# A change to a kernel

A Trainium2 kernel in Tile for eight cores. Each change is traced through the code before it is run; then its result is given, and at the end why.

## The inputs

From the reference program:

~~~python
D_MODEL = 1024
BATCH = 1
SEQ = 2048
DEPTH = 1
D_MIX = D_MODEL
D_CONV = D_MIX // 2
CONV_GROUPS = 8
CONV_WIDTH = 3
D_DELTA = D_MIX - D_CONV
DN_HEADS = 4
DN_HEAD_DIM = D_DELTA // DN_HEADS
DN_CONV_WIDTH = 4
DN_CHUNK = 64
N_GROUPS = 4
EXPERTS_PER_GROUP = 8
N_EXPERTS = N_GROUPS * EXPERTS_PER_GROUP
TOP_K = 2
D_EXPERT = D_MODEL // 4
MOE_BLOCK = 128
LN_EPS = 1e-5
RMS_EPS = 1e-6
DEEP_ALPHA = (2 * DEPTH) ** 0.25
DEEP_BETA = (8 * DEPTH) ** -0.25
IN_SPLITS = [D_CONV, D_CONV, D_CONV, 3 * D_DELTA, D_DELTA, DN_HEADS, DN_HEADS]
D_IN = sum(IN_SPLITS)
kernel_name = "hymba_conv_gdn_hiermoe_deepnorm_adaln"
_drawn_inputs = setup_float32
def setup_float32(seed: int = 0) -> dict:
    key = jax.random.key(0)
    ks = jax.random.split(key, 24)
    f32 = jnp.float32
    nrm = lambda k, shape, s: jax.random.normal(k, shape, f32) * s
    dt = jnp.exp(jax.random.uniform(ks[10], (DEPTH, DN_HEADS), f32, math.log(1e-3), math.log(1e-1)))
    return {
        "x": nrm(ks[0], (BATCH, SEQ, D_MODEL), 1.0),
        "c": nrm(ks[1], (BATCH, D_MODEL), 1.0),
        "w_ada": nrm(ks[2], (DEPTH, D_MODEL, 6 * D_MODEL), D_MODEL ** -0.5),
        "b_ada": nrm(ks[3], (DEPTH, 6 * D_MODEL), 0.01),
        "w_in": nrm(ks[4], (DEPTH, D_MODEL, D_IN), D_MODEL ** -0.5),
        "conv_w": nrm(ks[5], (DEPTH, CONV_WIDTH, D_CONV), CONV_WIDTH ** -0.5),
        "conv_norm_w": 1.0 + nrm(ks[6], (DEPTH, D_CONV), 0.01),
        "dn_conv_w": nrm(ks[7], (DEPTH, DN_CONV_WIDTH, 3 * D_DELTA), DN_CONV_WIDTH ** -0.5),
        "dn_A_log": jnp.log(jax.random.uniform(ks[8], (DEPTH, DN_HEADS), f32, 1.0, 16.0)),
        "dn_dt_bias": dt + jnp.log(-jnp.expm1(-dt)),
        "dn_norm_w": 1.0 + nrm(ks[9], (DEPTH, DN_HEAD_DIM), 0.01),
        "w_out": nrm(ks[11], (DEPTH, D_MIX, D_MODEL), D_MIX ** -0.5 * DEEP_BETA),
        "ln1_g": 1.0 + nrm(ks[12], (DEPTH, D_MODEL), 0.01),
        "ln1_b": nrm(ks[13], (DEPTH, D_MODEL), 0.01),
        "w_grp": nrm(ks[14], (DEPTH, D_MODEL, N_GROUPS), D_MODEL ** -0.5),
        "b_grp": nrm(ks[15], (DEPTH, N_GROUPS), 0.01),
        "w_exp": nrm(ks[16], (DEPTH, D_MODEL, N_EXPERTS), D_MODEL ** -0.5),
        "b_exp": nrm(ks[17], (DEPTH, N_EXPERTS), 0.01),
        "w_gate": nrm(ks[18], (DEPTH, N_EXPERTS, D_MODEL, D_EXPERT), D_MODEL ** -0.5),
        "w_up": nrm(ks[19], (DEPTH, N_EXPERTS, D_MODEL, D_EXPERT), D_MODEL ** -0.5),
        "w_down": nrm(ks[20], (DEPTH, N_EXPERTS, D_EXPERT, D_MODEL), D_EXPERT ** -0.5 * DEEP_BETA),
        "ln2_g": 1.0 + nrm(ks[21], (DEPTH, D_MODEL), 0.01),
        "ln2_b": nrm(ks[22], (DEPTH, D_MODEL), 0.01),
    }
def setup_float32(seed=0):
    import zlib
    import numpy as np
    out = dict(_drawn_inputs(seed))
    spreads = {}
    factors = {'b_ada': 3.171,
     'conv_norm_w': 8.0,
     'dn_norm_w': 8.0,
     'ln1_g': 3.837,
     'ln1_b': 3.66,
     'b_grp': 33.462,
     'b_exp': 8.0,
     'ln2_g': 30.684,
     'ln2_b': 31.103}
    for name, (base, spread) in spreads.items():
        noise = np.random.default_rng([zlib.crc32(name.encode()), seed]).standard_normal(out[name].shape)
        drawn = base * np.exp(spread * noise) if base else spread * noise
        out[name] = __import__('jax').numpy.asarray(drawn.astype(out[name].dtype))
    for name, factor in factors.items():
        out[name] = (out[name] * factor).astype(out[name].dtype)
    return out
def setup_inputs():
    return {k: jnp.asarray(v).astype(jnp.bfloat16) for k, v in setup_float32(0).items()}
~~~

## The kernel

This version passes the check below. Parts that the changes do not touch are left out, as marked.

~~~python
from contextlib import ExitStack
import numpy as np
from concourse import mybir
import concourse.bass as bass
from concourse.libnrt import CoreAddress, get_dma_mask_from_physical, logical_to_physical_core_id
F32, F16, BF, FR = mybir.dt.float32, mybir.dt.float16, mybir.dt.bfloat16, mybir.dt.float32r
ALU, ACT = mybir.AluOpType, mybir.ActivationFunctionType
G8 = [list(range(8))]
CAP = 48
ALPHA = 2.0 ** 0.25
LN_EPS, RMS_EPS = 1e-5, 1e-6
def input_shard_spec():
    return {}
def const_tables():
    i = np.arange(128)[:, None]
    j = np.arange(128)[None, :]
    t = [(i == j), (i <= j)]
    for lv in range(7):
        b = 1 << lv
        t.append(-1.0 * ((i // (2 * b) == j // (2 * b)) & ((i // b) % 2 == 1) & ((j // b) % 2 == 0)))
    t.append((i // 64 == j // 64) / 64.0)
    t.append((0 * i + j + 1)[:, :CAP])
    t.append(0 * i + 0 * j + 1.0)
    return np.concatenate([np.asarray(a, np.float32) for a in t], axis=1)
def kernel(tc, ins, outs):
# ... lines 26 to 29 left out
    c32 = nc.inline_tensor(np.ascontiguousarray(tab[:, :256]), name="c32tab")
    hmask = nc.inline_tensor(np.repeat((np.arange(8) > 0).astype(np.float32)[:, None], 128, 1), name="hmasktab")
    V, S, G, T = nc.vector, nc.scalar, nc.gpsimd, nc.tensor
    def mm(o, l, r, start=True, stop=True):
        return T.matmul(o, l, r, start=start, stop=stop)
    def rsqrt(o, i, eps, tmp, scale=1.0):
        S.activation(tmp, i, ACT.Ln, bias=eps, scale=scale)
        S.activation(o, tmp, ACT.Exp, scale=-0.5)
    def silu(o, p, th, pc):
        V.tensor_scalar(pc, p, -40.0, None, ALU.max)
        S.activation(th, pc, ACT.Exp, scale=-1.0)
        S.activation(th, th, ACT.Ln, bias=1.0)
        S.activation(th, th, ACT.Exp, scale=-1.0)
        V.tensor_tensor(o, th, pc, ALU.mult)
    top = ExitStack()
    with top:
        per = top.enter_context(tc.sbuf_pool(name="persist", bufs=1))
        S.preload_act_table_set("natural_log_exp_and_others")
        epst = per.tile([128, 3], F32, name="epst")
# ... lines 49 to 51 left out
        K16 = per.tile([128, 11 * 128 + CAP], F16, name="K16")
        K32 = per.tile([128, 256], F32, name="K32")
        ident, triu = K16[:, 0:128], K16[:, 128:256]
        blk64 = K16[:, 9 * 128:1280]
        ident32, triu32 = K32[:, 0:128], K32[:, 128:256]
        identb = per.tile([128, 128], BF, name="identb")
        ones32 = per.tile([128, 128], F32, name="ones32")
        onesb = per.tile([128, 128], FR, name="onesb")
        modT = per.tile([128, 8, 6], F32, name="modT")
        modT48 = modT[:].rearrange("p r i -> p (r i)")
        prm = per.tile([128, 128], F32, name="prm")
        prmB = per.tile([128, 37], F32, name="prmB")
        xt = per.tile([128, 2, 1024], BF, name="xt")
        wo16 = per.tile([128, 8, 1024], F16, name="wo16", tag="wo16")
        wt = [per.tile([128, 6144], BF, name=f"wt{g}", tag=f"wt{g}") for g in range(4)]
        wr = per.tile([128, 8, 36], BF, name="wr")
        yT = per.tile([128, 8, 256], F16, name="yT")
        psp = top.enter_context(tc.psum_pool(name="ps", bufs=1))
        pmx = []
        with tc.manual_schedule(engines={mybir.EngineType.SP, mybir.EngineType.PE, mybir.EngineType.Pool}), tc.sbuf_pool(name="ph1", bufs=1) as p1, tc.sbuf_pool(name="wk", bufs=2) as wk:
            cnt = [0, 0, 5]
            def ps(dt=F32, n=512):
                cnt[0] += 1
                if cnt[0] % cnt[2] == 4:
                    return psp.tile([128, n], dt, name="ps", tag="pq3", bufs=1)
                return psp.tile([128, n], dt, name="ps", tag="ps", bufs=4)
            def pf(dt=F32, n=512):
                cnt[1] += 1
                return psp.tile([128, n], dt, name="pf", tag=f"pq{cnt[1] % 3}", bufs=1)
            prow = p1.tile([128, 128], BF, name="prow")
            prowB = p1.tile([37, 128], BF, name="prowB")
            crow = p1.tile([8, 128], BF, name="crow")
            browA = p1.tile([2, 128], BF, name="browA")
            browB = p1.tile([4, 128], BF, name="browB")
            wadaA = p1.tile([128, 8, 256], BF, name="wadaA", tag="hT")
            wadaB = p1.tile([128, 8, 512], BF, name="wadaB", tag="vkuw")
            xh = p1.tile([3, 1024], BF, name="xh", tag="Lm")
            wz = p1.tile([128, 8, 520], BF, name="wz")
            alog = p1.tile([128, 2, 4], BF, name="alog")
            hm = p1.tile([128, 1], F32, name="hm")
            wiv = ins["w_in"][0].rearrange("(k p) n -> p k n", p=128)
            def wcol(col):
                if col >= 3072:
                    return wz, col - 3072
                g = (2, 3, 0, 1)[col // 768]
                return wt[g][:].rearrange("p (k n) -> p k n", k=8), col % 768
            def load_win(a, b):
                t, o = wcol(a)
                nc.sync.dma_start(out=t[:, :, o:o + b - a], in_=wiv[:, :, a:b])
# ... lines 101 to 119 left out
            V.tensor_copy(onesb[:], ones32[:])
            V.tensor_copy(identb[:], ident)
            pc = ps()
            cc16 = p1.tile([128, 8, 2], F16, name="cc16")
            cT, cl = cc16[:, :, 0], cc16[:, :, 1]
            cs = p1.tile([128, 2, 8], F32, name="cs")
            mm(pc[:, 0:8], crow[:], ident[0:8, 0:8])
            silu(cs[:, 0], pc[:, 0:8], cs[:, 0], cs[:, 1])
            V.tensor_copy(cT, cs[:, 0])
            V.tensor_tensor(cl, cs[:, 0], cT, ALU.subtract)
            def ada_cols(p, wada, brow, n, o):
                for i in range(n):
                    for kk in range(8):
                        mm(p[:, 3 * i:3 * i + 2], wada[:, kk, i * 128:(i + 1) * 128], cc16[:, kk, :], kk == 0, kk == 7)
                    mm(p[:, 3 * i + 2:3 * i + 3], brow[:], identb[0:n, i:i + 1])
                V.reduce_sum(o, p[:, 0:3 * n].rearrange("p (i t) -> p i t", t=3), axis=mybir.AxisListType.X)
            mymod = p1.tile([128, 6], F32, name="mymod")
            modA = per.tile([128, 8, 2], F32, name="modA")
            modB = per.tile([128, 8, 4], F32, name="modB")
# ... lines 139 to 145 left out
            gate = p1.tile([1, 4], F32, name="gate")
            nc.sync.dma_start(out=gate[:, 0:2], in_=modA[0:1, 0, :])
            load_win(2304, 2560)
            for i, nm in enumerate(("dn_A_log", "dn_dt_bias")):
                nc.sync.dma_start(out=alog[:, i, :], in_=ins[nm][0:1, :].to_broadcast([128, 4]))
            nc.sync.dma_start(out=wz[:], in_=wiv[:, :, 3072:3592])
            load_win(1536, 2048)
# ... lines 153 to 165 left out
            brb = p1.tile([1, 36], BF, name="brb")
# ... lines 167 to 174 left out
            diagc = p1.tile([128, 12, 128], BF, name="diagc")
            dgq, dgk, dgv = [p1.tile([128, 16, 128], BF, name=n, tag=n) for n in ("dgq", "dgk", "dgv")]
            def build(eng, d, col):
                if eng == 0:
                    G.tensor_scalar_mul(d, identb[:], prm[:, col:col + 1])
                elif eng == 1:
                    V.tensor_scalar(d, identb[:], prm[:, col:col + 1], None, ALU.mult)
                else:
                    S.activation(d, identb[:], ACT.Copy, scale=prm[:, col:col + 1])
            def builds(*ds):
                for d, m0, engs in ds:
                    for m in range(4):
                        for t in range(4):
                            build(engs[t % 2], d[:, t * 4 + m, :], 12 + t * 12 + m0 + m)
            builds((dgk, 4, (1, 2)), (dgv, 8, (0, 0)))
            for n in range(12):
                build(0, diagc[:, n, :], n)
            hT = p1.tile([128, 8, 260], F16, name="hT", tag="hT")
            s1p = p1.tile([128, 8], F32, name="s1p")
            V.tensor_scalar_add(s1p[:], modT48[:, 8:16], 1.0)
            pxh = ps(BF, 1024)
            for k in range(8):
                T.transpose(pxh[:, 4 * k:4 * k + 3], xh[:, k * 128:(k + 1) * 128], identb[0:3, 0:3])
            px = []
            for q in range(2):
                p = pf(BF, 1024)
                for k in range(4):
                    for c in range(2):
                        T.transpose(p[:, k * 256 + c * 128:k * 256 + c * 128 + 128], xt[:, c, (q * 4 + k) * 128:(q * 4 + k + 1) * 128], identb[:])
                px.append(p)
            hh = p1.tile([128, 8, 4], F32, name="hh")
            pxh_v = pxh[:, 0:32].rearrange("p (k t) -> p k t", t=4)[:, :, 0:3]
            V.tensor_tensor(hh[:, :, 0:3], pxh_v, s1p[:].unsqueeze(2).to_broadcast([128, 8, 3]), ALU.mult)
            V.tensor_tensor(hh[:, :, 0:3], hh[:, :, 0:3], modT48[:, 0:8].unsqueeze(2).to_broadcast([128, 8, 3]), ALU.add)
            V.tensor_scalar_mul(hT[:, :, 1:4], hh[:, :, 0:3], hm[:, 0:1])
            for k in range(8):
                src = px[k // 4][:, (k % 4) * 256:(k % 4) * 256 + 256]
                if k % 3 == 2:
                    S.activation(hT[:, k, 4:260], src, ACT.Identity, bias=modT48[:, k:k + 1], scale=s1p[:, k:k + 1])
                else:
                    V.tensor_scalar(hT[:, k, 4:260], src, s1p[:, k:k + 1], modT48[:, k:k + 1], ALU.mult, ALU.add)
            builds((dgq, 0, (1, 2)))
            def inproj(o, col):
                w, q = wcol(col)
                for k in range(8):
                    mm(o, w[:, k, q:q + 128], hT[:, k, 1:260], k == 0, k == 7)
            ba = p1.tile([128, 2, 8], F32, name="ba")
            def ba_mm():
                pba = ps()
                for c in range(2):
                    for k in range(8):
                        mm(pba[:, c * 8:c * 8 + 8], hT[:, k, 4 + c * 128:132 + c * 128], wz[:, k, 512:520], k == 0, k == 7)
                V.tensor_copy(ba[:], pba[:, 0:16].rearrange("p (c e) -> p c e", c=2))
            def sc(name, dt=F32):
                return p1.tile([128, 2, 4], dt, name=name)
            aexp = p1.tile([128, 4], F32, name="aexp")
            sa, sb_, sg, beta, gc, ge, egc, eend, ekend, scw = [sc(n) for n in ("sa", "sb_", "sg", "beta", "gc", "ge", "egc", "eend", "ekend", "scw")]
            eIe = p1.tile([128, 8], F32, name="eIe")
            lnb, ngc = sc("lnb"), sc("ngc")
            dtb = p1.tile([128, 4], F32, name="dtb")
            dec16 = p1.tile([128, 4, 2, 128], F16, name="dec16", tag="dec16")
            decT16 = p1.tile([128, 4, 2, 128], F16, name="decT16")
            erow = p1.tile([128, 4, 256], F16, name="erow")
            def gates1():
                V.tensor_copy(dtb[:], alog[:, 1, :])
                V.tensor_tensor(sa[:], ba[:, :, 4:8], dtb[:].unsqueeze(1).to_broadcast([128, 2, 4]), ALU.add)
                V.tensor_scalar(sb_[:], sa[:], -1.0, None, ALU.mult)
                V.tensor_tensor(sb_[:], sb_[:], sa[:], ALU.min)
                S.activation(sb_[:], sb_[:], ACT.Exp)
                S.activation(sb_[:], sb_[:], ACT.Ln, bias=1.0)
                S.activation(aexp[:], alog[:, 0, :], ACT.Exp)
                V.scalar_tensor_tensor(sg[:], sa[:], 0.0, sb_[:], ALU.max, ALU.add)
                V.scalar_tensor_tensor(sg[:], sg[:], -1.0, aexp[:].unsqueeze(1).to_broadcast([128, 2, 4]), ALU.mult, ALU.mult)
                V.tensor_scalar(lnb[:], ba[:, :, 0:4], -40.0, None, ALU.max)
                S.activation(lnb[:], lnb[:], ACT.Exp, scale=-1.0)
                S.activation(lnb[:], lnb[:], ACT.Ln, bias=1.0)
                S.activation(beta[:], lnb[:], ACT.Exp, scale=-1.0)
                V.tensor_scalar(lnb[:], lnb[:], -1.0, None, ALU.mult)
            def gates2():
                pg = ps()
# ... lines 255 to 262 left out
                V.tensor_copy(eIe[:].rearrange("p (h c) -> p c h", c=2), eend[:])
                V.tensor_scalar(ngc[:], gc[:], -1.0, None, ALU.mult)
                V.tensor_tensor(ekend[:], ge[:], gc[:], ALU.subtract)
                S.activation(ekend[:], ekend[:], ACT.Exp)
                V.tensor_tensor(scw[:], beta[:], egc[:], ALU.mult)
            def decay_rows(hp):
                pr = ps()
                for h2 in range(2):
                    for c in range(2):
                        mm(pr[:, (h2 * 2 + c) * 128:(h2 * 2 + c + 1) * 128], sg[:, c, hp * 2 + h2:hp * 2 + h2 + 1].to_broadcast([128, 128]), triu32)
                return pr
            def decays(hp):
                pr = decay_rows(hp)
                dec = wk.tile([128, 2, 2, 128], F32, name="dec", tag="th", bufs=5)
                for h2 in range(2):
                    for c in range(2):
                        V.tensor_scalar(dec[:, h2, c], pr[:, (h2 * 2 + c) * 128:(h2 * 2 + c + 1) * 128], gc[:, c, hp * 2 + h2:hp * 2 + h2 + 1], 0.0, ALU.subtract, ALU.max)
                for h2 in range(2):
                    for c in range(2):
                        S.activation(dec16[:, hp * 2 + h2, c], dec[:, h2, c], ACT.Exp, scale=-1.0, bias=lnb[:, c, hp * 2 + h2:hp * 2 + h2 + 1])
            def decays_t(hp):
                pr = decay_rows(hp)
                decT = wk.tile([128, 2, 2, 128], F32, name="decT", tag="th", bufs=5)
                for h2 in range(2):
                    for c in range(2):
                        V.tensor_scalar(decT[:, h2, c], pr[:, (h2 * 2 + c) * 128:(h2 * 2 + c + 1) * 128], gc[:, c, hp * 2 + h2:hp * 2 + h2 + 1], 0.0, ALU.subtract, ALU.min)
                sl = slice(hp * 2, hp * 2 + 2)
                S.activation(erow[:, sl].rearrange("p h t -> p (h t)"), pr[:], ACT.Exp)
                S.activation(decT16[:, sl], decT[:], ACT.Exp)
                G.tensor_tensor(decT16[:, sl].rearrange("p h c t -> p (h c) t"), decT16[:, sl].rearrange("p h c t -> p (h c) t"),
                                triu.unsqueeze(1).to_broadcast([128, 4, 128]), ALU.mult)
            raws = {}
            def proj(col0, hp):
                raw = wk.tile([128, 2, 260], F16, name="raw", bufs=4)
                for i in range(2):
                    p = ps()
                    inproj(p[:, 0:259], col0 + (hp * 2 + i) * 128)
                    S.copy(raw[:, i, 1:260], p[:, 0:259])
                raws[col0, hp] = raw
            def taps(col0, dg, dst, hp):
                raw = raws[col0, hp]
                pcv = ps()
                for i in range(2):
                    m = hp * 2 + i
                    for tap in range(4):
                        mm(pcv[:, i * 256:i * 256 + 256], dg[:, tap * 4 + m, :], raw[:, i, 1 + tap:257 + tap], tap == 0, tap == 3)
                th = wk.tile([128, 512], F32, name="th", tag="th", bufs=5)
                pc = wk.tile([128, 512], F32, name="pc", tag="th", bufs=5)
                silu(dst[:, hp * 2:hp * 2 + 2].rearrange("p h t -> p (h t)"), pcv[:], th[:], pc[:])
            qT = p1.tile([128, 4, 256], F16, name="qT")
            kT = p1.tile([128, 4, 256], F16, name="kT")
            vT = p1.tile([128, 4, 256], F16, name="vT")
            sqs = {}
            def l2sq(dst, hp):
                f = dst[:, hp * 2:hp * 2 + 2].rearrange("p h t -> p (h t)")
                sq = wk.tile([128, 512], FR, name="sq")
                V.tensor_tensor(sq[:], f, f, ALU.mult)
                sqs[hp] = sq
            def l2n(dst, hp, cst):
                f = dst[:, hp * 2:hp * 2 + 2].rearrange("p h t -> p (h t)")
                p = ps()
                mm(p[:], onesb[:], sqs[hp][:])
                rs = wk.tile([128, 512], F32, name="rs", tag="th", bufs=5)
                lt = wk.tile([128, 512], F32, name="lt", tag="th", bufs=5)
                rsqrt(rs[:], p[:], epst[:, 0:1], lt[:])
                V.scalar_tensor_tensor(f, f, cst, rs[:], ALU.mult, ALU.mult)
            Lm = p1.tile([128, 4, 2, 128], F16, name="Lm", tag="Lm")
            def kk(hp):
                p = ps()
                for i in range(4):
                    h, c = hp * 2 + i // 2, i % 2
                    kk_ = kT[:, h, c * 128:c * 128 + 128]
                    mm(p[:, i * 128:i * 128 + 128], kk_, kk_)
                V.tensor_tensor(flat(Lm, hp), p[:], flat(dec16, hp), ALU.mult)
            def flat(t, hp):
                return t[:, hp * 2:hp * 2 + 2].rearrange("p h c t -> p (h c t)")
            def u3(t, hp):
                return t[:, hp * 2:hp * 2 + 2].rearrange("p h c t -> p (h c) t")
            vkuw = p1.tile([128, 2, 8, 256], F16, name="vkuw", tag="vkuw")
            vkb, uw = vkuw[:, 0], vkuw[:, 1]
            ke = p1.tile([128, 8, 128], F16, name="ke")
            qkT = p1.tile([128, 8, 128], F16, name="qkT")
            def prep_vk(hp):
                pv = ps(F16, 1024)
                for i in range(4):
                    h, c = hp * 2 + i // 2, i % 2
                    T.transpose(pv[:, i * 128:i * 128 + 128], vT[:, h, c * 128:c * 128 + 128], ident)
                    T.transpose(pv[:, 512 + i * 128:640 + i * 128], kT[:, h, c * 128:c * 128 + 128], ident)
                units = [(i, hp * 2 + i // 2, i % 2, hp * 4 + i, pv[:, 512 + i * 128:640 + i * 128]) for i in range(4)]
                for i, h, c, u, kps in units:
                    S.activation(vkb[:, u, 0:128], pv[:, i * 128:i * 128 + 128], ACT.Copy, scale=beta[:, c, h:h + 1])
                    S.activation(vkb[:, u, 128:256], kps, ACT.Copy, scale=scw[:, c, h:h + 1])
                for i, h, c, u, kps in units:
                    V.tensor_scalar(ke[:, u, :], kps, ekend[:, c, h:h + 1], None, ALU.mult)
            def prep_qk(hp):
                p = ps()
                for i in range(4):
                    h, c = hp * 2 + i // 2, i % 2
                    mm(p[:, i * 128:i * 128 + 128], kT[:, h, c * 128:c * 128 + 128], qT[:, h, c * 128:c * 128 + 128])
                V.tensor_tensor(qkT[:, hp * 4:hp * 4 + 4].rearrange("p a b -> p (a b)"), p[:], flat(decT16, hp), ALU.mult)
            wexp = [None] * 4
            zz = p1.tile([128, 4, 256], F32, name="zz")
            G2, B2 = per.tile([128, 8], F32, name="G2"), per.tile([128, 8], F32, name="B2")
            wrg = per.tile([128, 8, 36], F32, name="wrg")
            rbias = per.tile([36, 1], F32, name="rbias")
            def ginproj(o, col):
                w, q = wcol(col)
                for k in range(8):
                    mm(o, w[:, k, q:q + 128], hT[:, k, 1:260], k == 0, k == 7)
                    if k % 4 == 3:
                        yield
            def load_expert(j):
                wexp[j] = per.tile([128, 6144], BF, name=f"wexp{j}", tag=f"wt{j}")
                for w, nm in enumerate(("w_gate", "w_up", "w_down")):
                    nc.sync.dma_start(out=wexp[j][:, w * 2048:w * 2048 + 2048].rearrange("p (k n) -> p k n", k=2 if w == 2 else 8),
                                      in_=ins[nm][0, bass.ds(pid * 4 + j, 1)].rearrange("o (k p) n -> p (o k) n", p=128))
            y1s = {}
            def zblock(m):
                pz = pf()
                yield from ginproj(pz[:, 0:259], 3072 + m * 128)
                th = wk.tile([128, 512], F32, name="thz")
                silu(zz[:, m, :], pz[:, 3:259], th[:, 0:256], th[:, 256:512])
            def modB_send():
                ppB = pf()
                mm(ppB[:, 0:37], prowB[:], identb[0:37, 0:37])
                V.tensor_copy(prmB[:], ppB[:, 0:37])
                ada_cols(pf(), wadaB, browB, 4, mymod[:, 2:6])
                with tc.collective(replica_groups=G8, shared_outs=[modB[:]], sems=1) as cc:
                    inc = cc.remote_dma_broadcast_einops(modB[:], mymod[:, 2:6], remote_sem=cc.sems[0], repeat="R p f -> S p R f")
                    cc.wait_inc(cc.sems[0], inc, acquire=[modB[:]])
            g1r = p1.tile([128, 1024], F32, name="g1r")
            blkb = p1.tile([128, 128], FR, name="blkb")
            wr32 = p1.tile([128, 8, 36], F32, name="wr32")
            def modB_use():
                V.tensor_copy(modT48[:, 16:48], mB)
                g1v = per.tile([128, 8], F32, name="g1v")
                V.tensor_scalar_mul(g1v[:], modT48[:, 16:24], 1.0 / ALPHA)
                g1h = per.tile([128, 2, 8], F16, name="g1h")
                V.tensor_copy(g1h[:, 0], g1v[:])
                V.tensor_tensor(g1h[:, 1], g1v[:], g1h[:, 0], ALU.subtract)
                for hf in range(2):
                    p = pf()
                    for k in range(4):
                        for t in range(2):
                            mm(p[:, k * 128:k * 128 + 128], g1h[:, t, hf * 4 + k:hf * 4 + k + 1].to_broadcast([128, 128]), ident, t == 0, t == 1)
                    S.copy(g1r[:, hf * 512:hf * 512 + 512], p[:])
                    yield
                lg, lb = prmB[:, 0:8], prmB[:, 8:16]
                s2p = per.tile([128, 8], F32, name="s2p")
# ... lines 412 to 416 left out
            def fold(k):
                w_out = wk.tile([128, 1024], BF, name="w_out")
                nc.sync.dma_start(out=w_out[:], in_=ins["w_out"][0, k * 128:k * 128 + 128])
                G.tensor_tensor(wo16[:, k], w_out[:], g1r[:], ALU.mult)
            def router_w():
                V.tensor_copy(wr32[:], wr[:])
                V.tensor_tensor(wrg[:], wr32[:], G2[:].unsqueeze(2).to_broadcast([128, 8, 36]), ALU.mult)
                br32 = p1.tile([1, 36], F32, name="br32")
                V.tensor_copy(br32[:], brb[:])
                pb = pf()
                for k in range(8):
                    mm(pb[0:36, 0:1], wr32[:, k], B2[:, k:k + 1], k == 0, False)
                mm(pb[0:36, 0:1], br32[:], ones32[0:1, 0:1], False, True)
                V.tensor_copy(rbias[:], pb[0:36, 0:1])
            def convblock(m):
                i = m % 2
                if i == 0:
                    y1s[m // 2] = wk.tile([128, 2, 256], F32, name="y1")
# ... lines 435 to 437 left out
                csb = wk.tile([128, 260], F32, name="csb")
                S.copy(csb[:, 1:260], pC[:, 0:259])
                yield from ginproj(pU[:, 0:259], 1024 + m * 128)
                tcu = wk.tile([128, 260], F16, name="tcu")
# ... lines 442 to 444 left out
                bsb = wk.tile([128, 256], F32, name="bsb")
# ... lines 446 to 451 left out
            def convnorm(mp):
                y1 = y1s[mp]
                sq = wk.tile([128, 512], FR, name="sqc", tag="thz")
# ... lines 455 to 458 left out
                rs = wk.tile([128, 512], F32, name="rsc", tag="thz")
                lt = wk.tile([128, 512], F32, name="ltc", tag="thz")
# ... lines 461 to 464 left out
            def outproj_conv():
                cnt[2] = 1
                pmx.extend(psp.tile([128, 512], F32, name=f"pq{i}", tag=f"pq{i}", bufs=1) for i in range(4))
                for c in range(2):
# ... lines 469 to 477 left out
            def filler():
                yield from zblock(0)
                ks = iter(range(8))
                def with_folds(units):
                    for _ in units:
                        k = next(ks, None)
                        if k is not None:
                            fold(k)
                        yield
# ... lines 487 to 499 left out
            fl = filler()
            def fill(n):
                for _ in range(n):
                    next(fl, None)
            K0, Q0, V0 = 2048, 1536, 2560
            proj(K0, 0)
            proj(K0, 1)
            ba_mm()
            gates1()
            taps(K0, dgk, kT, 0)
            taps(K0, dgk, kT, 1)
            proj(Q0, 0)
            gates2()
            l2sq(kT, 0)
            l2n(kT, 0, 1.0)
            decays(0)
            l2sq(kT, 1)
            l2n(kT, 1, 1.0)
            decays(1)
            proj(Q0, 1)
# ... lines 520 to 523 left out
            QS = 128.0 ** -0.5
            slots = [
                lambda: taps(Q0, dgq, qT, 0),
                lambda: (taps(Q0, dgq, qT, 1), proj(V0, 0), fill(1)),
                lambda: (fill(1), proj(V0, 1)),
                lambda: (l2sq(qT, 0), taps(V0, dgv, vT, 0)),
                lambda: (fill(2), l2sq(qT, 1)),
                lambda: (l2n(qT, 0, QS), taps(V0, dgv, vT, 1)),
                lambda: (fill(2), l2n(qT, 1, QS)),
                lambda: (fill(1), decays_t(0), load_expert(1)),
                lambda: (fill(2), prep_vk(0)),
                lambda: (fill(1), decays_t(1)),
                lambda: (fill(2), prep_vk(1)),
                lambda: (fill(1), prep_qk(0)),
                lambda: (fill(1), prep_qk(1)),
                lambda: V.tensor_tensor(erow[:], qT[:], erow[:], ALU.mult),
            ]
            Tc = [None, None]
            Uc = [None, None]
            idb = ident.unsqueeze(1).to_broadcast([128, 4, 128])
            Lbs = {}
            def mask_l(lv):
                for hp in range(2):
                    Lb = wk.tile([128, 4, 128], F16, name="Lb", bufs=8)
                    mk = K16[:, (2 + lv) * 128:(3 + lv) * 128].unsqueeze(1).to_broadcast([128, 4, 128])
                    eng = V if lv < 2 else G
                    eng.tensor_tensor(Lb[:], u3(Lm, hp), mk, ALU.mult)
                    Lbs[lv, hp] = Lb
            for lv in range(3):
                mask_l(lv)
            for lv in range(7):
# ... lines 555 to 557 left out
                if lv == 3:
                    Ie = p1.tile([128, 4, 2, 128], F16, name="Ie", tag="dec16")
                    for hp in range(2):
                        G.tensor_tensor(Ie[:, hp * 2:hp * 2 + 2].rearrange("p h c t -> p (h c) t"), ident.unsqueeze(1).to_broadcast([128, 4, 128]),
                                        eIe[:, hp * 4:hp * 4 + 4].unsqueeze(2).to_broadcast([128, 4, 128]), ALU.mult)
                for hp in range(2):
                    Lb = Lbs[lv, hp]
                    pz = ps()
                    for i in range(4):
                        mm(pz[:, i * 128:i * 128 + 128], Lb[:, i], ident if lv == 0 else Uc[hp][:, i])
                    if lv == 0:
                        Un = wk.tile([128, 4, 128], F16, name=f"U{hp}", bufs=2)
                        Tn = wk.tile([128, 4, 128], F16, name=f"T{hp}", bufs=2)
# ... lines 571 to 573 left out
                    else:
                        Z = wk.tile([128, 4, 128], F16, name="Z", bufs=3)
# ... lines 576 to 581 left out
                for hp in range(2):
                    Z = Zs[hp]
                    Un = wk.tile([128, 4, 128], F16, name=f"U{hp}", bufs=2)
                    Tn = wk.tile([128, 4, 128], F16, name=f"T{hp}", bufs=2) if lv < 6 else None
# ... lines 586 to 589 left out
                    if lv < 6:
                        pt = ps()
                        for i in range(4):
                            o = pt[:, i * 128:i * 128 + 128]
                            mm(o, Z[:, i], Tc[hp][:, i], True, hp == 0)
                            if hp:
                                mm(o, ident, Tc[hp][:, i], False, True)
                        if hp:
                            S.copy(Tn[:].rearrange("p a b -> p (a b)"), pt[:])
# ... lines 599 to 602 left out
            for hp in range(2):
                for q in range(2):
                    p = ps()
                    for i in range(2):
                        mm(p[:, i * 256:i * 256 + 256], Uc[hp][:, q * 2 + i], vkb[:, hp * 4 + q * 2 + i, :])
                    (S.copy if q else V.tensor_copy)(uw[:, hp * 4 + q * 2:hp * 4 + q * 2 + 2].rearrange("p a b -> p (a b)"), p[:])
            AT = p1.tile([128, 8, 128], F16, name="AT")
            A0 = p1.tile([128, 4, 128], F16, name="A0")
            Bm = p1.tile([128, 8, 128], F16, name="Bm")
            for hp in range(2):
                pa = ps()
                pb = [ps(), ps()]
                for i in range(4):
                    u = hp * 4 + i
                    mm(pa[:, i * 128:i * 128 + 128], uw[:, u, 128:256], ke[:, u, :])
                    mm(pb[i // 2][:, (i % 2) * 256:(i % 2) * 256 + 256], ke[:, u, :], uw[:, u, :])
                V.tensor_tensor(AT[:, hp * 4:hp * 4 + 4].rearrange("p a b -> p (a b)"), flat(Ie, hp), pa[:], ALU.subtract)
                for q in range(2):
                    V.tensor_tensor(A0[:, hp * 2 + q], Ie[:, hp * 2 + q, 0], pb[q][:, 128:256], ALU.subtract)
                    S.copy(Bm[:, hp * 4 + q * 2:hp * 4 + q * 2 + 2], pb[q][:].rearrange("p (c t) -> p c t", c=2)[:, :, 0:128])
            ex = p1.tile([128, 4, 2, 192], F16, name="ex", tag="dgk")
            exr = p1.tile([128, 8, 192], F16, name="exr", tag="dgq")
            Ssc = p1.tile([128, 8, 64], F16, name="Ssc")
            Sin = p1.tile([128, 4, 128], F16, name="Sin", tag="decT16")
            S0 = p1.tile([128, 8, 64], F16, name="S0")
            pA, pB = ps(), ps()
            for h in range(4):
                mm(pA[:, h * 128:h * 128 + 128], A0[:, h], AT[:, h * 2 + 1])
                o = pB[:, h * 128:h * 128 + 128]
                mm(o, AT[:, h * 2 + 1], Bm[:, h * 2], True, False)
                mm(o, ident, Bm[:, h * 2 + 1], False, True)
            V.tensor_copy(ex[:, :, 0, 0:128], pA[:].rearrange("p (h t) -> p h t", h=4))
            S.copy(ex[:, :, 1, 0:128], pA[:].rearrange("p (h t) -> p h t", h=4))
# ... lines 636 to 639 left out
            GT = p1.tile([128, 8, 128], F16, name="GT", tag="Lm")
            for hp in range(2):
# ... lines 642 to 645 left out
                V.tensor_tensor(GT[:, hp * 4:hp * 4 + 4].rearrange("p a b -> p (a b)"), erow[:, hp * 2:hp * 2 + 2].rearrange("p h t -> p (h t)"), p[:], ALU.subtract)
            fill(8)
            V.memset(Ssc[:, 0], 0.0)
            V.tensor_copy(Ssc[:, 1], exr[:, 0, 128:192])
            for r in range(1, 7):
                p = ps()
                mm(p[:, 0:64], exr[:, r, 0:128], Ssc[:, r])
                V.tensor_tensor(Ssc[:, r + 1], p[:, 0:64], exr[:, r, 128:192], ALU.add)
                fill(1)
            with tc.collective(replica_groups=G8, shared_outs=[S0[:]], sems=1) as cc:
                inc = cc.remote_dma_broadcast_einops(S0[:], Ssc[:], remote_sem=cc.sems[0], rearrange="R p S t -> S p R t")
                cc.wait_inc(cc.sems[0], inc, acquire=[S0[:]])
            fill(10)
            S0h = S0[:].rearrange("p (h a) t -> p h (a t)", a=2)
            p = ps()
            for h in range(4):
                o = p[:, h * 128:h * 128 + 128]
                mm(o, ident, Bm[:, h * 2], True, False)
                mm(o, AT[:, h * 2], S0h[:, h], False, True)
            S.copy(Sin[:].rearrange("p h t -> p (h t)"), p[:])
            ones128 = p1.tile([128, 128], FR, name="ones128")
            V.tensor_scalar_mul(ones128[:], ones32[:], 1.0 / 128.0)
            fill(2)
            pos, sqo = [], []
            for hp in range(2):
# ... lines 671 to 677 left out
                sq = wk.tile([128, 512], FR, name="sq")
                S.activation(sq[:], po[:], ACT.Square)
                pos.append(po)
                sqo.append(sq)
            fill(2)
            for hp in range(2):
                p = ps()
                mm(p[:], ones128[:], sqo[hp][:])
                rs = wk.tile([128, 512], F32, name="rs32", tag="th", bufs=5)
                lt = wk.tile([128, 512], F32, name="lt", tag="th", bufs=5)
                rsqrt(rs[:], p[:], epst[:, 0:1], lt[:])
                t1 = wk.tile([128, 512], F32, name="t1", tag="th", bufs=5)
                V.scalar_tensor_tensor(t1[:], pos[hp][:], prmB[:, 36:37], rs[:], ALU.mult, ALU.mult)
                V.tensor_tensor(yT[:, 4 + hp * 2:6 + hp * 2].rearrange("p h t -> p (h t)"), t1[:], zz[:, hp * 2:hp * 2 + 2].rearrange("p h t -> p (h t)"), ALU.mult)
                fill(1)
            fill(100)
            load_expert(2)
            load_expert(3)
        moe(tc, nc, ins, out, per, mm, locals())
def moe(tc, nc, ins, out, per, mm, E):
    V, S, G, T = nc.vector, nc.scalar, nc.gpsimd, nc.tensor
    yT, wo16, xt, prmB, modT48, rsqrt, silu, epst, ident, ident32, identb, ones32 = [E[n] for n in ("yT", "wo16", "xt", "prmB", "modT48", "rsqrt", "silu", "epst", "ident", "ident32", "identb", "ones32")]
    G2, B2, wrg, rbias, wexp, K16, pmx, psp = [E[n] for n in ("G2", "B2", "wrg", "rbias", "wexp", "K16", "pmx", "psp")]
    iota = K16[:, 1280:1280 + CAP]
    ones16 = K16[:, 1280 + CAP:1408 + CAP]
    triu = K16[:, 128:256]
    IT = CAP // 16
    NS = 8 * CAP
    AX = mybir.AxisListType
    EPE, EDVE, EACT = mybir.EngineType.PE, mybir.EngineType.DVE, mybir.EngineType.Activation
    with tc.sbuf_pool(name="m1", bufs=1) as p1, tc.sbuf_pool(name="mw", bufs=2) as wk, ExitStack() as order:
        order.enter_context(tc.manual_schedule(engines={EPE, EDVE, EACT}))
        def ps(dt=F32, n=512):
            return psp.tile([128, n], dt, name="ps", tag="ps", bufs=4)
        def pq(i):
            return psp.tile([128, 512], F32, name=f"pq{i}", tag=f"pq{i}", bufs=1)
        n16 = p1.tile([128, 2, 1024], F16, name="n16")
        nTs = p1.tile([128, 2, 8, 128], F32, name="nTs")
        gts = p1.tile([128, 2, 32], F32, name="gts")
        msk = p1.tile([128, 2, 32], F16, name="msk")
# ... lines 718 to 721 left out
        lT = p1.tile([36, 256], F32, name="lT")
        rowt = p1.tile([128, 3, 1024], F16, name="rows")
        rowsb = p1.tile([128, 2, 1024], BF, name="rowsb")
        ag, ab, g2r, l2g, l2b = [rowt[:, j] for j in range(3)] + [rowsb[:, j] for j in range(2)]
        vec = p1.tile([128, 5, 8], F16, name="vec")
# ... lines 727 to 730 left out
        V.tensor_copy(vec[:, 4], prmB[:, 24:32])
        def row_mm(js, bank=None, evs=None):
            for j in js:
                for hf in range(2):
                    p = ps() if bank is None else pq(bank + hf)
                    for k in range(4):
                        mm(p[:, k * 128:k * 128 + 128], vec[:, j, hf * 4 + k:hf * 4 + k + 1].to_broadcast([128, 128]), ident)
                    args = ((rowt[:, j] if j < 3 else rowsb[:, j - 3])[:, hf * 512:hf * 512 + 512], p[:])
                    S.copy(*args) if evs is None else evs.append(args)
        st = [wk.tile([128, 2, 6], F32, name="st") for c in range(2)]
        mv = [wk.tile([128, 2], F32, name="mv") for c in range(2)]
        rstd = [wk.tile([128, 1], F32, name="rstd") for c in range(2)]
        nmr = [wk.tile([128, 1], F32, name="nmr") for c in range(2)]
        n32 = [wk.tile([128, 1024], F32, name="n32", tag="t", bufs=2) for c in range(2)]
        def ln_scale(c):
            V.bn_aggr(mv[c][:], st[c][:].rearrange("p a b -> p (a b)"))
            rsqrt(rstd[c][:], mv[c][:, 1:2], epst[:, 2:3], rstd[c][:])
        def ln_shift(c):
            V.scalar_tensor_tensor(nmr[c][:], mv[c][:, 0:1], -1.0, rstd[c][:], ALU.mult, ALU.mult)
        def to_t(c, q):
            pt = ps()
            for k in range(4):
                T.transpose(pt[:, k * 128:k * 128 + 128], n32[c][:, (q * 4 + k) * 128:(q * 4 + k) * 128 + 128], ident32)
            return pt
        def from_t(c, q, pt):
            (S.copy if q else V.tensor_copy)(nTs[:, c, 4 * q:4 * q + 4].rearrange("p k t -> p (k t)"), pt[:])
        def logits(c):
            plT = ps()
            for k in range(8):
                mm(plT[0:36, 0:128], wrg[:, k], nTs[:, c, k], k == 0, k == 7)
            V.tensor_scalar(lT[:, c * 128:c * 128 + 128], plT[0:36, 0:128], rbias[:, 0:1], None, ALU.add)
        V.bn_stats(st[0][:, 0], pmx[0][:])
        V.bn_stats(st[0][:, 1], pmx[1][:])
        evs = []
        for _ in range(2):
            warm = ps()
            for q in range(2):
                mm(warm[:], ident, wo16[:, 0, 0:512])
        ln_scale(0)
        V.bn_stats(st[1][:, 0], pmx[2][:])
        ln_shift(0)
        for hf in range(2):
            S.activation(n32[0][:, hf * 512:hf * 512 + 512], pmx[hf][:], ACT.Identity, bias=nmr[0][:, 0:1], scale=rstd[0][:, 0:1])
        V.bn_stats(st[1][:, 1], pmx[3][:])
        ln_scale(1)
# ... lines 776 to 780 left out
        from_t(0, 0, t00)
        S.activation(n32[1][:, 512:1024], pmx[3][:], ACT.Identity, bias=nmr[1][:, 0:1], scale=rstd[1][:, 0:1])
        from_t(0, 1, t01)
        G.tensor_copy(n16[:, 1], n32[1][:])
# ... lines 785 to 795 left out
        for c in range(2):
            T.transpose(pl[:, c * 36:c * 36 + 36], lT[:, c * 128:c * 128 + 128], ident32[0:36, 0:36])
        order.close()
        order.enter_context(tc.manual_schedule(engines={EPE}))
        row_mm(range(2, 3))
        lo = p1.tile([128, 2, 36], F32, name="lo")
        V.tensor_copy(lo[:].rearrange("p c e -> p (c e)"), pl[:, 0:72])
        gm = wk.tile([128, 2], F32, name="gm")
        V.reduce_max(gm[:], lo[:, :, 0:4], axis=AX.X)
        pen = wk.tile([128, 2, 4], F32, name="pen")
        V.tensor_tensor(pen[:], lo[:, :, 0:4], gm[:].unsqueeze(2).to_broadcast([128, 2, 4]), ALU.is_lt)
        lm = wk.tile([128, 2, 4, 8], F32, name="lm")
        for c in range(2):
            V.scalar_tensor_tensor(lm[:, c], pen[:, c].unsqueeze(2).to_broadcast([128, 4, 8]), -1e30, lo[:, c, 4:36].rearrange("p (g e) -> p g e", g=4), ALU.mult, ALU.add)
        m8 = wk.tile([128, 2, 8], F32, name="m8")
        for c in range(2):
            V.max(m8[:, c], lm[:, c].rearrange("p g e -> p (g e)"))
        lmf = lm[:].rearrange("p c g e -> p c (g e)")
        V.tensor_tensor(msk[:], lmf, m8[:, :, 1:2].to_broadcast([128, 2, 32]), ALU.is_ge)
        pcu = ps()
        mm(pcu[:, 0:32], triu, msk[:, 0])
# ... lines 817 to 819 left out
        pos = p1.tile([128, 2, 32], F16, name="pos")
        V.tensor_tensor(pos[:].rearrange("p c e -> p (c e)"), pcu[:, 0:64], msk[:].rearrange("p c e -> p (c e)"), ALU.mult)
        posv = pos[:].rearrange("p c (s j) -> p (c s) j", j=4)
        OHa = p1.tile([128, 4, 16, CAP], F16, name="OHa", tag="OH")
        OH = [OHa[:, j] for j in range(4)]
        rxa = p1.tile([128, 4, 8, 8, CAP], F16, name="rxa", tag="rx")
        rx = [rxa[:, j] for j in range(4)]
        yra = per.tile([128, 2, IT, 1024], F16, name="yra", tag="wo16")
        yrb = p1.tile([128, 2, IT, 1024], F16, name="yrb")
        yr = [(yra, yrb)[j // 2][:, j % 2] for j in range(4)]
        PT = p1.tile([128, 4, IT, 256], F16, name="PT")
        acc = p1.tile([128, 2, 1024], F16, name="acc")
        lft = p1.tile([128, 2, 32], F32, name="lft")
        ovi = p1.tile([128, 1], mybir.dt.int32, name="ovi")
        def dispatch(j):
            V.tensor_tensor(OH[j], posv[:, :, j:j + 1].to_broadcast([128, 16, CAP]), iota.unsqueeze(1).to_broadcast([128, 16, CAP]), ALU.is_equal)
            sx = wk.tile([128, 8, 8, CAP], F16, name="sx")
            for k in range(8):
                p = ps()
                for c in range(2):
                    mm(p[:, 0:NS], n16[:, c, k * 128:k * 128 + 128], OH[j][:, c * 8:c * 8 + 8].rearrange("p s a -> p (s a)"), c == 0, c == 1)
                pv = p[:, 0:NS].rearrange("p (s a) -> p s a", a=CAP)
                if k % 2:
                    S.activation(sx[:, :, k, :], pv, ACT.Identity, bias=B2[:, k:k + 1], scale=G2[:, k:k + 1])
                else:
                    V.tensor_scalar(sx[:, :, k, :], pv, G2[:, k:k + 1], B2[:, k:k + 1], ALU.mult, ALU.add)
            with tc.collective(replica_groups=G8, shared_outs=[rx[j]], sems=1) as cc:
                i0 = cc.remote_dma_broadcast_einops(rx[j], sx[:], remote_sem=cc.sems[0], rearrange="R p S k a -> S p R k a")
                cc.wait_inc(cc.sems[0], i0, acquire=[rx[j]])
        def expert(j):
            hid = wk.tile([128, 2, IT, 8, 16], F16, name="hid")
            for f in range(2):
# ... lines 852 to 856 left out
                th = wk.tile([128, NS], F32, name="th2")
                pcl = wk.tile([128, NS], F16, name="pcl")
# ... lines 859 to 861 left out
        def down(j, hid):
            ys = wk.tile([128, IT, 1024], F16, name="ys")
# ... lines 864 to 877 left out
        ovc = p1.tile([128, 1], F32, name="ovc")
        def count_left():
            pov = ps()
            mm(pov[:, 0:1], ones32[:], ovc[:])
            V.tensor_copy(ovi[:], pov[:, 0:1])
        def gates():
            dg = wk.tile([128, 2, 4], F32, name="dg")
            V.tensor_tensor(dg[:], lo[:, :, 0:4], gm[:].unsqueeze(2).to_broadcast([128, 2, 4]), ALU.subtract)
            eg = wk.tile([128, 2, 4], F32, name="eg")
            S.activation(eg[:], dg[:], ACT.Exp)
            eg_ = wk.tile([128, 2], F32, name="gs")
            V.reduce_sum(eg_[:], eg[:], axis=AX.X)
            d2 = wk.tile([128, 2], F32, name="d2")
# ... lines 891 to 895 left out
            de = wk.tile([128, 2, 32], F32, name="de")
            V.tensor_tensor(de[:], lmf, m8[:, :, 0:1].to_broadcast([128, 2, 32]), ALU.subtract)
            S.activation(de[:], de[:], ACT.Exp)
            V.tensor_tensor(gts[:], msk[:], d2[:].unsqueeze(2).to_broadcast([128, 2, 32]), ALU.mult)
            V.tensor_tensor(gts[:], gts[:], de[:], ALU.mult)
            V.tensor_scalar(lft[:], pos[:], float(CAP), None, ALU.is_gt)
            V.reduce_max(ovc[:], lft[:], axis=AX.XY)
            V.tensor_tensor(lft[:], lft[:], gts[:], ALU.mult)
        def ptgate(j):
            gtv = gts[:].rearrange("p c (s j) -> p (c s) j", j=4)
            GO = wk.tile([128, IT, 16, 16], F16, name="GO")
            for i in range(IT):
                G.tensor_tensor(GO[:, i], OH[j][:, :, i * 16:i * 16 + 16], gtv[:, :, j:j + 1].to_broadcast([128, 16, 16]), ALU.mult)
            pt = ps(F16, 1024)
            for i in range(IT):
                for c in range(2):
                    T.transpose(pt[:, i * 256 + c * 128:i * 256 + c * 128 + 128], GO[:, i, c * 8:c * 8 + 8].rearrange("p s a -> p (s a)"), ident)
            S.copy(PT[:, j].rearrange("p i t -> p (i t)"), pt[:, 0:IT * 256])
        def residual():
            for c in range(2):
                G.tensor_tensor(acc[:, c], n16[:, c], ag, ALU.mult)
                G.tensor_tensor(acc[:, c], acc[:, c], ab, ALU.add)
        pacc = [pq(i) for i in range(4)]
        def combine(j, cs):
            for c in cs:
                for hf in range(2):
                    for i in range(IT):
                        mm(pacc[c * 2 + hf][:], PT[:, j, i, c * 128:c * 128 + 128], yr[j][:, i, hf * 512:hf * 512 + 512], j + i == 0, j == 3 and i == IT - 1)
# ... lines 924 to 947 left out
        with tc.If(nov > 0):
            hT2 = p1.tile([128, 8, 256], F16, name="hT2", tag="OH")
# ... lines 950 to 952 left out
            ecol = wk.tile([128, 32], F32, name="ecol")
# ... lines 954 to 956 left out
            key = wk.tile([128, 32], F32, name="ekey")
            V.tensor_scalar(key[:], pec[:, 0:32], 0.0, None, ALU.is_gt)
            nef = wk.tile([128, 1], F32, name="nef")
            V.reduce_sum(nef[:], key[:], axis=AX.X)
            eint = wk.tile([128, 33], mybir.dt.int32, name="eint", bufs=1)
            V.tensor_copy(eint[:, 32:33], nef[:])
            erk = wk.tile([128, 32], F32, name="erk")
# ... lines 964 to 972 left out
            with tc.For_i(0, nle, 1) as n:
                e = nc.values_load(eint[0:1, bass.ds(n, 1)], min_val=0, max_val=31)
                we = p1.tile([128, 6144], BF, name="we", tag="rx")
# ... lines 976 to 978 left out
                gcol = wk.tile([128, 2], F32, name="gcol")
                V.tensor_copy(gcol[:].unsqueeze(2), lft[:, :, bass.ds(e, 1)])
                hid = wk.tile([128, 2, 256], F16, name="hidf", tag="hid")
                for f in range(2):
# ... lines 983 to 987 left out
                    th = wk.tile([128, NS], F32, name="th2")
                    pcl = wk.tile([128, NS], F16, name="pcl")
                    silu(th[:, 0:256], pg[:, 0:256], th[:, 0:256], pcl[:, 0:256])
                    V.tensor_tensor(hid[:, f], th[:, 0:256], pu[:, 0:256], ALU.mult)
                for c in range(2):
                    for hf in range(2):
# ... lines 994 to 997 left out
                        tf = wk.tile([128, 512], F32, name="tf", bufs=1)
# ... lines 999 to 1004 left out
        ob = p1.tile([128, 2, 1024], BF, name="ob")
        oall = [per.tile([128, 2, 2, 1024], BF, name=f"oall{q}", tag=f"wt{q}") for q in range(4)]
        rank = nc.partition_id()
        order.close()
        order.enter_context(tc.manual_schedule(engines={EPE, EDVE, EACT}))
        for c in range(2):
            combine(3, (c,))
        st = [wk.tile([128, 2, 6], F32, name="st") for c in range(2)]
        t16 = [wk.tile([128, 1024], F16, name="t16", tag="sx") for c in range(2)]
        def ln2(c):
            V.bn_aggr(mv[c][:], st[c][:].rearrange("p a b -> p (a b)"))
            rsqrt(rstd[c][:], mv[c][:, 1:2], epst[:, 1:2], rstd[c][:])
            V.scalar_tensor_tensor(nmr[c][:], mv[c][:, 0:1], -1.0, rstd[c][:], ALU.mult, ALU.mult)
        def scale2(c, hf):
            S.activation(t16[c][:, hf * 512:hf * 512 + 512], pacc[c * 2 + hf][:], ACT.Identity, bias=nmr[c][:, 0:1], scale=rstd[c][:, 0:1])
        def affine2(c, hf):
            sl = slice(hf * 512, hf * 512 + 512)
            V.tensor_tensor(t16[c][:, sl], t16[c][:, sl], l2g[:, sl], ALU.mult)
            V.tensor_tensor(ob[:, c, sl], t16[c][:, sl], l2b[:, sl], ALU.add)
        def direct2(c, hf):
            sl = slice(hf * 512, hf * 512 + 512)
            V.scalar_tensor_tensor(t16[c][:, sl], pacc[c * 2 + hf][:], mv[c][:, 0:1], l2g[:, sl], ALU.subtract, ALU.mult)
            V.scalar_tensor_tensor(ob[:, c, sl], t16[c][:, sl], rstd[c][:, 0:1], l2b[:, sl], ALU.mult, ALU.add)
# ... lines 1028 to 1052 left out
~~~

## The check

Each version is built for the chip and then run in the instruction-level simulator with its race detector on. The run must end, and the outputs must be finite and agree with the reference within bounds. A version can fail by a data race, a semaphore race, a deadlock, NaN or inf, wrong values, a read of memory that it has not written, or a refusal by the build. The simulator fills memory that was never written with NaN and refuses most reads of bytes that still belong to an earlier tile. Tile gives a tile its slot at its first write; tiles of one tag take their slots in the order in which the code first writes them, while other ready work may be reordered; a deadlock over slots is found when the kernel is built.

## Change 1, to the kernel above

~~~diff
--- before.py
+++ after.py
@@ -186,6 +186,8 @@
                     for m in range(4):
                         for t in range(4):
                             build(engs[t % 2], d[:, t * 4 + m, :], 12 + t * 12 + m0 + m)
+            front = ExitStack()
+            front.enter_context(tc.manual_schedule(engines={mybir.EngineType.DVE, mybir.EngineType.Activation}))
             builds((dgk, 4, (1, 2)), (dgv, 8, (0, 0)))
             for n in range(12):
                 build(0, diagc[:, n, :], n)
@@ -213,6 +215,7 @@
                     S.activation(hT[:, k, 4:260], src, ACT.Identity, bias=modT48[:, k:k + 1], scale=s1p[:, k:k + 1])
                 else:
                     V.tensor_scalar(hT[:, k, 4:260], src, s1p[:, k:k + 1], modT48[:, k:k + 1], ALU.mult, ALU.add)
+            front.close()
             builds((dgq, 0, (1, 2)))
             def inproj(o, col):
                 w, q = wcol(col)
@@ -343,17 +346,17 @@
             ke = p1.tile([128, 8, 128], F16, name="ke")
             qkT = p1.tile([128, 8, 128], F16, name="qkT")
             def prep_vk(hp):
-                pv = ps(F16, 1024)
+                pv, pk = ps(F16, 1024), ps(F16, 1024)
+                for p, src in ((pk, kT), (pv, vT)):
+                    for i in range(4):
+                        h, c = hp * 2 + i // 2, i % 2
+                        T.transpose(p[:, i * 128:i * 128 + 128], src[:, h, c * 128:c * 128 + 128], ident)
                 for i in range(4):
                     h, c = hp * 2 + i // 2, i % 2
-                    T.transpose(pv[:, i * 128:i * 128 + 128], vT[:, h, c * 128:c * 128 + 128], ident)
-                    T.transpose(pv[:, 512 + i * 128:640 + i * 128], kT[:, h, c * 128:c * 128 + 128], ident)
-                units = [(i, hp * 2 + i // 2, i % 2, hp * 4 + i, pv[:, 512 + i * 128:640 + i * 128]) for i in range(4)]
-                for i, h, c, u, kps in units:
-                    S.activation(vkb[:, u, 0:128], pv[:, i * 128:i * 128 + 128], ACT.Copy, scale=beta[:, c, h:h + 1])
-                    S.activation(vkb[:, u, 128:256], kps, ACT.Copy, scale=scw[:, c, h:h + 1])
-                for i, h, c, u, kps in units:
-                    V.tensor_scalar(ke[:, u, :], kps, ekend[:, c, h:h + 1], None, ALU.mult)
+                    S.activation(vkb[:, hp * 4 + i, 0:128], pv[:, i * 128:i * 128 + 128], ACT.Copy, scale=beta[:, c, h:h + 1])
+                k4 = pk[:, 0:512].rearrange("p (h c t) -> p h c t", h=2, c=2)
+                for o, g in ((vkb[:, hp * 4:hp * 4 + 4, 128:256], scw), (ke[:, hp * 4:hp * 4 + 4, :], ekend)):
+                    V.tensor_tensor(o.rearrange("p (h c) t -> p h c t", c=2), k4, g[:, :, hp * 2:hp * 2 + 2].rearrange("p c h -> p h c").unsqueeze(3).to_broadcast([128, 2, 2, 128]), ALU.mult)
             def prep_qk(hp):
                 p = ps()
                 for i in range(4):
@@ -535,7 +538,7 @@
                 lambda: (fill(1), decays_t(1)),
                 lambda: (fill(2), prep_vk(1)),
                 lambda: (fill(1), prep_qk(0)),
-                lambda: (fill(1), prep_qk(1)),
+                lambda: (fill(1), prep_qk(1), cnt.__setitem__(0, cnt[0] + 3)),
                 lambda: V.tensor_tensor(erow[:], qT[:], erow[:], ALU.mult),
             ]
             Tc = [None, None]
~~~

### Trace

1. The hunks in order.
 - Hunk 1: `front` opens `tc.manual_schedule` for DVE and Activation, inside the outer one for SP, PE and Pool, before `builds((dgk, ...))`.
 - Hunk 2: `front.close()` after the `hT` loop. The span covers `dgk`, `dgv`, `diagc`, `s1p`, `pxh`, `px`, `hh` and `hT`.
 - Hunk 3: `prep_vk` takes two F16 PSUM tiles, `pk` for k and `pv` for v. The k products for `vkb[..., 128:256]` and `ke` become two `V.tensor_tensor` per `hp`, replacing four ACT copies and four `V.tensor_scalar`.
 - Hunk 4: the slot with `prep_qk(1)` also adds 3 to `cnt[0]`, which picks the `ps` or `pq3` tag.

2. Hunk 1, order on DVE. In code order DVE runs the `dgk` builds with even `t` (`engs[t % 2]` with `(1, 2)`: t=0 and 2 on V, t=1 and 3 on S), 8 each. Then come `s1p`, the two `hh` operations, `hT[:, :, 1:4]`, and `hT[:, k, 4:260]` for k=0,1,3,4,6,7. ACT runs its 8 builds, then k=2 and k=5. `dgv` and `diagc` are all engine 0, Pool, which the outer schedule already names.

3. Can fixing that order close a cycle? For one, an instruction of the span must wait for something later in the code. The builds read `identb` and `prm`. `V.tensor_copy(identb[:], ident)` stands above; the writer of `prm` is in left-out lines, and its readers were already at this place in code order. `s1p` reads `modT48[:, 8:16]`, whose writer is also not printed; `modB_use` later writes only columns 16:48. `hh` reads `pxh`, whose transposes precede it, and `hT` reads `px`, likewise. Every printed producer is earlier in the text.

4. Slots in the span. `hT` has tag `hT`, shared with `wadaA`. `wadaA` feeds the modA computation that precedes `s1p`; the only later printed ada use, in `modB_send`, names `wadaB`, of tag `vkuw`. So `hT` waits for earlier code only. `pxh` is one `ps()` tile and `px` two `pf` tiles in two consecutive pq tags of three. `xh` and `Lm` share a tag, but `Lm` is first written in `kk`, after the span. `dgk` and `dgq` lend their slots to `ex` and `exr` only near the end. Program order on five engines is consistent with all of these edges.

5. Hunk 2. `front` was entered inside the outer `with` and closes inside it, so the contexts unwind last in, first out. `builds((dgq, ...))` follows outside the inner one. Whether the inner set adds to the outer or replaces it is not printed. If it replaces, PE, SP and Pool may be reordered in the span; dependencies are still tracked per tile, and `pxh` and the two `px` each have their own tag or buffer, so no value depends on it. A raised error for nesting cannot be read from the code either way.

6. Hunk 3, indices. For `hp=0`, i=0..3 gives (h,c) = (0,0),(0,1),(1,0),(1,1); `pk[:, i*128:...]` is filled from `kT[:, h, c*128...]`. `k4` views columns 0:512 with h of 2 and c of 2, so column h2*256+c*128+t, the same as i=h2*2+c. The output `vkb[:, 0:4, 128:256]` splits u into (h c), u=h2*2+c, the old `hp*4+i`. `g[:, :, 0:2]` is [p, c, h], turned to [p, h, c], so it gives `scw[p, c, hp*2+h2]`, as before. For `hp=1` the slices are u=4..7 and h=2,3. The products agree, with `ekend` treated alike.

7. Legality. The output has free steps 512, 256, 1 elements for `vkb` (row of 256 per u), or 256, 128, 1 for `ke`. `k4` has 256, 128, 1, and the scalar table 1, 4, 0. Each has three free dims, and the Trainium skill describes the tensor_tensor layout as three 3-D patterns. Only one tensor input is in PSUM; `scw` and `ekend` are F32 in SBUF. A 2-byte PSUM read by VectorE is allowed; the outputs are in SBUF. All start at partition 0, so no quadrant issue arises. Shapes are [128,2,2,128] on all three.

8. Are all read bytes written? `pk[:, 0:512]` gets four transposes of 128 columns, `pv[:, 0:512]` four; columns 512:1024 are no longer touched or read. `scw` and `ekend` are written in `gates2`, called before the slots. `vkuw`'s 0:128 columns come from ACT and 128:256 from V for every u over both calls, and the later readers `vkb[:, hp*4+q*2+i, :]` find all 256.

9. The bank count. [128, 1024] F16 is 2 KiB, one bank. `pv` and `pk` are separate tiles, so ACT reading `pv` and V reading `pk` do not meet in a bank, where the old code had both on one. Transposes are even, unit-step runs of 128.

10. The order of first writes. `pv` is created before `pk`, but PE writes `pk` first. If both carry tag `ps`, the slot goes at first write, `pk` then `pv`, in code order. If one is `pq3`, the tags differ. Neither needs the other's release, so no wait on itself arises.

11. Does `pk` hang on a slot? V's write to `vkb` needs the `vkuw` slot from `wadaB`, whose readers are in `modB_send`. The place of its call is left out. The old ACT copies needed the same slot at the same place, while now two PSUM tiles may be held instead of one. Slots before `prep_vk(0)` run fills of 1+1+2+2+2+1, plus the 2 in its own slot, 11 in all. `zblock(0)`, the first filler work, yields twice; the exact place of `modB_send` is unseen.

12. Hunk 4, the counter. Two `prep_vk` calls add one extra count each: +2. Then +3 makes +5, and with `cnt[2]` at 5 the phase after `prep_qk(1)` is the old one. `cnt` is a list, `__setitem__` returns None, and the tuple is discarded.

13. In between the phase is shifted by 1, then 2. Could a group then need two `pq3` tiles at once? `pq3` recurs every fifth call. `prep_vk` holds two consecutive tiles, at most one on `pq3`; `prep_qk` and `decay_rows` one; the level loop's printed tiles `pz` and `pt` are read straight after their matmuls. A later tile on `pq3` waits for an earlier reader on DVE or ACT, which are free of the inner schedule by then. The group `pa`, `pb[0]`, `pb[1]` comes after the restoration. If `outproj_conv` ran, `cnt[2] = 1` would leave the tag `ps` always, harmless to the shift.

14. WAR on `ke` and `vkb`: each is written once per u before the matmuls that read it, and the V and ACT writes hit disjoint columns. Tile orders the readers behind both.

15. Weighing: no fault was met. The riskiest new access is the broadcast table operand in `V.tensor_tensor(o.rearrange(...), k4, g[...]...)`; `.rearrange("p c h -> p h c")` matches `k4`'s h, c order and closes it. Remaining doubt lies with the nested schedule and the unseen place of `modB_send`. The forecast is a pass.

Verdict before the run: it passes the check (chance of passing: 84 in 100).

### Result

The version passed the check.

## Why change 1 passed

A near version deadlocked:

~~~text
concourse.bass_interp.DeadlockException: Deadlock detected!
Tile pq3_1598 (needed by I-1602, InstMatmult from kernel.py::34) is waiting for a slot of tag 'pq3' (without tag= or offset=, a tile's tag is its name) of pool 'ps' (bufs=1); all of that tag's slots are held by ps_1574.
If the tiles on a line above must be live at the same time, raise bufs= for their tag or give some of them another tag.
Core 0, ins I-1604, InstMatmult from kernel.py::34 deadlocked waiting for instruction I-1602, InstMatmult from kernel.py::34 to start in instruction I-1604
[cut]
~~~

From that version to this one:

~~~diff
--- before.py
+++ after.py
@@ -539,5 +539,5 @@
                 lambda: (fill(2), prep_vk(1)),
                 lambda: (fill(1), prep_qk(0)),
-                lambda: (fill(1), prep_qk(1)),
+                lambda: (fill(1), prep_qk(1), cnt.__setitem__(0, cnt[0] + 3)),
                 lambda: V.tensor_tensor(erow[:], qT[:], erow[:], ALU.mult),
             ]
~~~

The easiest break is the `ps()` rotation: `if cnt[0] % cnt[2] == 4` sends every fifth call to tag `pq3`, which has `bufs=1`. The two `prep_vk` calls now take two tiles each, adding two counts. `cnt.__setitem__(0, cnt[0] + 3)` brings the total to five, so tiles drawn afterwards get the same tags as in the passing kernel.

The near version lacks only that addition and runs two counts ahead. Its message has `pq3_1598` waiting for the slot held by `ps_1574`. A tile named `pq3` is what `outproj_conv` makes in `pmx.extend(...)`. The holder is likely a `po`: its allocation is left out, but among the printed tiles only `pos` stays live across a later `fill(2)`.

Its last reader, `V.scalar_tensor_tensor(t1[:], pos[hp][:], ...)`, needs `rs`, and so `mm(p[:], ones128[:], sqo[hp][:])`. PE keeps code order under the manual schedule, so that matmul cannot pass the one waiting for `pq3`. The message shows this order where I-1604 waits for I-1602 to start; whether I-1604 is that very matmul is not shown. The likely cycle is matmul, slot, reader, later matmul. The rule, from code and message, is that the last reader of a one-slot tile must not depend on PE work ordered behind the PE instruction that needs the slot. The build's slot check finds it, so the near version reaches no chip.

The trace in hindsight. The forecast was right. Step 12 decided it: 2 + 3 = 5 restores the phase. It did not say what the phase protects; step 13 looked only at tiles before the restoration and at `pa`, `pb`, and passed over `po`, which is likely still live when `outproj_conv` claims `pq3` itself.

Step 11 is false: "1+1+2+2+2+1, plus the 2 in its own slot, 11 in all". The printed slots before `prep_vk(0)` give 1+1+2+2+1 = 7, and 9 with its own 2.

Steps 3, 4, 11 and 13 leaned on left-out lines (`prm`, modA, the call of `modB_send`, `outproj_conv`). The pass settles for the build and simulator that the nested schedule is accepted and that the `vkuw` slot is free in time; the exact place of `modB_send` stays unseen.

To carry over. When a change adds calls to a rotating PSUM allocator with a one-slot tag, recount the phase for all later tiles, and check those held across interleaved work that claims the same tag on an engine kept in code order.
